# Modulated residual block with linear recurrent unit, gated delta rule and feed-forward

A Trainium2 kernel in Tile, and a series of changes to it. Each change is traced through the code, then its result is given.

The kernel streams the first 4096 columns of the modulation weights through TensorE in 32 pieces, turns the sums into per-column scales and shifts, and forms normalised, feature-major inputs for a context of 256 rows and a latent of 512 rows. Projection tiles are accumulated in PSUM and handed to `evac` generators, which feed a linear recurrent unit (`lru_ctx`, `lru_lat`, `lru_y`) and a gated delta rule (`Group.run`). These generators are Python tasks interleaved by `slot`; a yield places no instruction and marks where other tasks may place theirs. SBUF pages come from tag `pg` (29 slots), `ld` (5), `q8` (8), `A` (7), `S` (4) and `macc` (1), and every `bank()` from one tag of 8 PSUM slots. Semaphores and slot releases follow from the recorded reads and writes of each tile; gate values, products and keys pass through DRAM tiles such as `gateD` and `prodD`.

## The inputs

The reference program's inputs, by name, type and shape:

~~~text
x: float32 [1, 512, 2048]
c: float32 [1, 2048]
ctx: float32 [1, 256, 2048]
c_ctx: float32 [2048]
w_mod: float32 [1, 2048, 12288]
b_mod: float32 [1, 12288]
norm_w: float32 [1, 4, 2048]
w_in: float32 [1, 2048, 6176]
lru_conv_w: float32 [1, 4, 1024]
lru_conv_b: float32 [1, 1024]
lru_gate_w: float32 [1, 2, 2, 8, 128, 128]
lru_gate_b: float32 [1, 2, 2, 1024]
lru_lambda: float32 [1, 2, 1024]
gdn_conv_w: float32 [1, 4, 3072]
gdn_a_log: float32 [1, 2, 8]
gdn_dt_bias: float32 [1, 2, 8]
gdn_norm_w: float32 [1, 128]
w_out: float32 [1, 2048, 2048]
w_ff1: float32 [1, 2048, 8192]
w_ff2: float32 [1, 8192, 2048]
~~~

## The kernel

This version passes the check below. Parts that the changes do not touch are left out, as marked.

~~~python
import math
from contextlib import ExitStack
import concourse.bass as bass
import concourse.tile as tile
from concourse import mybir
F32 = mybir.dt.float32
F32R = mybir.dt.float32r
I32 = mybir.dt.int32
AF = mybir.ActivationFunctionType
ALU = mybir.AluOpType
AX = mybir.AxisListType
PSUM = bass.MemoryType.PSUM
DRAM = bass.MemoryType.DRAM
P = 128
D = 2048
KT = 16
LAT = 512
CTX = 256
H = 8
EPS = 1e-6
MAGIC = float(0x5F3759DF)
MAGICN = MAGIC - float(2 ** 22) - float(2 ** 31)
ET = mybir.EngineType
WIN = dict(zip((ET.PE, ET.SP, ET.Activation, ET.DVE, ET.Pool), (3, 3, 2, 1, 3)))
def build(tc, A, out, stop=None, dump=None):
    nc = tc.nc
    V, S, G, T, SP = nc.vector, nc.scalar, nc.gpsimd, nc.tensor, nc.sync
    es = ExitStack()
    with es:
        cp = es.enter_context(tc.tile_pool(name="const", bufs=1))
        wp = es.enter_context(tc.tile_pool(name="weights", bufs=2))
        pp = es.enter_context(tc.tile_pool(name="pages", bufs=29))
        ld_n = 5
        pg = ps = es.enter_context(tc.tile_pool(name="psum", bufs=8, space=PSUM))
        dp = es.enter_context(tc.tile_pool(name="dram", bufs=1, space=DRAM))
        cnt = [0]
        def nm(s):
            cnt[0] += 1
            return f"{s}_{cnt[0]}"
        def page(dt=F32, tag="pg", shape=(P, 512), bufs=None):
            kw = {} if bufs is None else {"bufs": bufs}
            return pp.tile(list(shape), dt, tag=tag, name=nm(tag), **kw)
        def bank(pool=None, tag="b"):
            return (pool or ps).tile([P, 512], F32, tag=tag, name=nm("bk"))
        def const(shape, dt, name):
            return cp.tile(list(shape), dt, name=name, tag=name)
        def tt(e, out, a, b, op):
            e.tensor_tensor(out=out, in0=a, in1=b, op=op)
        def stt(out, a, s, b, op0, op1):
            V.scalar_tensor_tensor(out=out, in0=a, scalar=s, in1=b, op0=op0, op1=op1)
        def split(src, hi, lo, lo_eng=None):
            S.copy(hi, src)
            tt(lo_eng or V, lo, src, hi.bitcast(F32), ALU.subtract)
        ident = const([P, P], F32, "ident")
        ones = const([P, P], F32, "ones")
        G.memset(ones, 1.0)
        def select(name, op, mult, patt, dt=F32):
            t = const([P, P], dt, name)
            G.affine_select(out=t, in_=ones, compare_op=op, fill=0.0, base=0,
                            pattern=[[patt, P]], channel_multiplier=mult)
            return t
        G.affine_select(out=ident, in_=ones, compare_op=ALU.is_equal, fill=0.0, base=0,
                        pattern=[[-1, P]], channel_multiplier=1)
        LE = select("LE", ALU.is_ge, -1, 1)
        GE = select("GE", ALU.is_ge, 1, -1)
        GT = select("GT", ALU.is_gt, 1, -1)
        LT = select("LT", ALU.is_gt, -1, 1)
        GTr = const([P, P], F32R, "GTr")
        LTr = const([P, P], F32R, "LTr")
        S.copy(GTr, GT)
        S.copy(LTr, LT)
        sel = const([4, 2], F32, "sel")
        G.affine_select(out=sel, in_=ones[:4, :2], compare_op=ALU.is_ge, fill=0.0, base=0,
                        pattern=[[-2, 2]], channel_multiplier=1)
        G.affine_select(out=sel, in_=sel, compare_op=ALU.is_ge, fill=0.0, base=1,
                        pattern=[[2, 2]], channel_multiplier=-1)
        def rows(ap):
            return ap.rearrange("(r p) -> r p", p=P)
        v1 = page(shape=(P, P), tag="pg")
        SP.dma_start(v1[0:16], rows(A["c"][0]))
        SP.dma_start(v1[16:32], rows(A["c_ctx"]))
        wmod = A["w_mod"][0].rearrange("(k p) f -> p k f", p=P)
        def quad(nm_, dt=F32R):
            return pp.tile([P, 4, 512], dt, tag="q8", name=nm(nm_), bufs=8)
        mpieces = [(f, kind, k) for f in range(4) for kind in range(2) for k in range(0, 16, 4)]
        mraw = {}
        def mload(j):
            if j < len(mpieces):
                f, kind, k = mpieces[j]
                col = kind * D + f * 512
                mraw[j] = quad("mr", F32)
                SP.dma_start(mraw[j], wmod[:, k:k + 4, col:col + 512])
        SP.dma_start(v1[32:128], rows(A["b_mod"][0]))
        for j in range(4):
            mload(j)
        v2 = page(shape=(P, P), tag="pg")
        SP.dma_start(v2[0:16], rows(A["norm_w"][0, 0]))
        SP.dma_start(v2[16:32], rows(A["norm_w"][0, 2]))
        SP.dma_start(v2[32:40], rows(A["lru_conv_b"][0]))
        SP.dma_start(v2[40:72], A["lru_conv_w"][0].rearrange("j (r p) -> (j r) p", p=P))
        SP.dma_start(v2[72:104], A["lru_gate_b"][0].rearrange("d g (r p) -> (d g r) p", p=P))
        SP.dma_start(v2[104:120], A["lru_lambda"][0].rearrange("d (r p) -> (d r) p", p=P))
        SP.dma_start(v2[120:121], A["gdn_norm_w"])
        v3 = page(shape=(P, P), tag="pg")
        SP.dma_start(v3[0:96], A["gdn_conv_w"][0].rearrange("j (r p) -> (j r) p", p=P))
        alog = const([P, 32], F32, "alog")
        SP.dma_start(alog[:, 0:16], A["gdn_a_log"].rearrange("o d h -> o (d h)").to_broadcast([P, 16]))
        SP.dma_start(alog[:, 16:32], A["gdn_dt_bias"].rearrange("o d h -> o (d h)").to_broadcast([P, 16]))
        c1 = const([P, P], F32, "c1")
        c2 = const([P, P], F32, "c2")
        c3 = const([P, 96], F32, "c3")
        for src, n, dst in ((v1, 128, c1), (v2, 121, c2), (v3, 96, c3)):
            b = bank()
            T.transpose(b[:, :n], src[:n, :], ident[:n, :n])
            V.tensor_copy(dst[:, :n], b[:, :n])
        bmod = c1[:, 32:128]
        nw0, nw2 = c2[:, 0:16], c2[:, 16:32]
        cvb = c2[:, 32:40]
        cvw = c2[:, 40:72].rearrange("p (j r) -> p j r", j=4)
        gdw = c3.rearrange("p (j r) -> p j r", j=4)
        gnw = c2[:, 120:121]
        sc_t = const([P, 32], F32, "sc_t")
        silc = const([P, 32], F32, "silc")
        S.activation(sc_t, c1[:, 0:32], AF.Tanh, scale=0.5)
        stt(silc, sc_t, 1.0, c1[:, 0:32], ALU.add, ALU.mult)
        V.tensor_scalar_mul(silc, silc, 0.5)
        cst = const([P, 16, 4], F32R, "cst")
        for j in range(2):
            src = silc[:, 16 * j:16 * j + 16]
            V.tensor_copy(cst[:, :, 2 * j], src)
            tt(V, cst[:, :, 2 * j + 1], src, cst[:, :, 2 * j].bitcast(F32), ALU.subtract)
        sm = es.enter_context(tc.tile_pool(name="small", bufs=4))
        def rsqrt(x, w):
            y = sm.tile([P, 16], I32, tag="rq_y", name=nm("rqy"))[:, :w]
            t = sm.tile([P, 16], F32, tag="rq_t", name=nm("rqt"))[:, :w]
            V.tensor_scalar(out=y, in0=x.bitcast(I32), scalar1=-0.5, scalar2=MAGIC, op0=ALU.mult, op1=ALU.add)
            yf = y.bitcast(F32)
            for _ in range(3):
                stt(t, yf, -0.5, yf, ALU.mult, ALU.mult)
                tt(V, t, t, x, ALU.mult)
                stt(yf, t, 1.5, yf, ALU.add, ALU.mult)
            return yf
        def softplus(dst, x, w):
            def st(n):
                return sm.tile([P, 128], F32, tag="sp_" + n, name=nm("sp" + n), bufs=1)[:, :w]
# ... lines 146 to 160 left out
        def rnorm(parts):
            acc = sm.tile([P, 4], F32, tag="acc", name=nm("acc"))
            for q in range(4):
                junk = page()
                S.activation(junk, parts[q], AF.Square, accum_out=acc[:, q:q + 1])
            return rfin(acc)
        def rfin(acc):
            h = sm.tile([P, 1], F32, tag="ms", name=nm("ms"))
            y = sm.tile([P, 1], I32, tag="rc_y", name=nm("rcy"))
            t = sm.tile([P, 1], F32, tag="rc_t", name=nm("rct"))
# ... lines 171 to 177 left out
            return yf
        def load_normed(src, t):
            xs = [page(tag="ld", bufs=ld_n) for _ in range(4)]
            for q in range(4):
                SP.dma_start(xs[q], src[0, t * P:(t + 1) * P, q * 512:(q + 1) * 512])
            r = rnorm(xs)
            res = []
            for q in range(4):
                o = page()
                V.tensor_scalar(out=o, in0=xs[q], scalar1=r, scalar2=0.0, op0=ALU.mult, op1=ALU.add)
                res.append(o)
            return res
        def v4(t):
            return t.rearrange("p (u i) -> p u i", i=P)
        def transp(src):
            b = bank()
            for i in range(4):
                T.transpose(b[:, i * P:(i + 1) * P], src[:, i * P:(i + 1) * P], ident)
            return b
        def to_fm(src, hi, lo, sc4, sh4):
            b = transp(src)
            x = page()
            sh = [P, 4, P]
            tt(V, v4(x), v4(b), sc4.unsqueeze(2).to_broadcast(sh), ALU.mult)
            tt(V, v4(x), v4(x), sh4.unsqueeze(2).to_broadcast(sh), ALU.add)
            if not isinstance(hi, list):
                hi, lo = [hi], [lo]
            n = 4 // len(hi)
            for i, (h, l) in enumerate(zip(hi, lo)):
                xv = v4(x)[:, i * n:(i + 1) * n, :]
                S.copy(h, xv)
                tt(G, l, xv, h.bitcast(F32), ALU.subtract)
        xctx = [load_normed(A["ctx"], t) for t in range(2)]
        def wpiece(src, nk, cols, eng=(V, V)):
            r = wp.tile([P, 1024], F32, tag="wr", name=nm("wr"), bufs=3)
            rv = r[:, :nk * cols].rearrange("p (k f) -> p k f", f=cols)
            SP.dma_start(rv, src)
            res = []
            n = nk * cols // 2
            for i in range(2):
                h = wp.tile([P, 512], F32R, tag="wh", name=nm("wh"), bufs=3)
                l = wp.tile([P, 512], F32R, tag="wl", name=nm("wl"), bufs=3)
                split(r[:, i * n:(i + 1) * n], h[:, :n], l[:, :n], eng[i])
                hv, lv = (x[:, :n].rearrange("p (k f) -> p k f", f=cols) for x in (h, l))
                res += [(hv[:, k, :], lv[:, k, :]) for k in range(nk // 2)]
            return res
        scol = const([P, 2, 16], F32, "scol")
        shc = const([P, 2, 16], F32, "shc")
        A_BUFS = 7
        def hctx(f):
            if f < 3:
                return [page(F32R, shape=(P, 2, 256)) for _ in range(2)]
            x = pp.tile([P, 4, 256], F32R, tag="A", name=nm("Hc"), bufs=A_BUFS)
            return [x[:, 0:2], x[:, 2:4]]
        Hc = [(hctx(f), hctx(f)) for f in range(4)]
        def mod_cols(f, kind, pm):
            mrow = page()[:4]
            V.tensor_copy(mrow, pm[:4, :])
            yield
            b = bank()
            bv = b[:, 0:8].rearrange("p (k j) -> p k j", j=2)
            for k in range(4):
                T.matmul(bv[:, k, :], mrow[:, k * P:(k + 1) * P], sel, start=True, stop=True)
            dst = (shc, scol)[kind][:, :, 4 * f:4 * f + 4]
            bm = bmod[:, kind * 16 + 4 * f:kind * 16 + 4 * f + 4]
            for j in range(2):
                tt(V, dst[:, j, :], bv[:, :, j], bm, ALU.add)
                if kind == 1:
                    stt(dst[:, j, :], dst[:, j, :], 1.0, nw0[:, 4 * f:4 * f + 4], ALU.add, ALU.mult)
            if kind == 1:
                for t in range(2):
                    yield
                    ts_ = slice(t * P, (t + 1) * P)
                    to_fm(xctx[t][f], [x[:, :, ts_] for x in Hc[f][0]], [x[:, :, ts_] for x in Hc[f][1]],
                          scol[:, 1, 4 * f:4 * f + 4], shc[:, 1, 4 * f:4 * f + 4])
        late = []
        for j, (f, kind, k0) in enumerate(mpieces):
            if k0 == 0:
                pm = bank(pg)
            r = mraw.pop(j)
            h, l = quad("mh"), quad("ml")
            for i in range(0, 4, 2):
                S.copy(h[:, i:i + 2], r[:, i:i + 2])
            for i in range(4):
                tt(G if i == 2 else V, l[:, i], r[:, i], h[:, i].bitcast(F32), ALU.subtract)
            mload(j + 4)
            for i in range(4):
                k = k0 + i
                T.matmul(pm[:4, :], cst[:, k, :], h[:, i], start=k == 0, stop=False)
                T.matmul(pm[:4, :], cst[:, k, :], l[:, i], start=False, stop=k == 15)
            for g in list(late):
                if next(g, 0) == 0:
                    late.remove(g)
            if k0 == 12:
                late.append(mod_cols(f, kind, pm))
                next(late[-1])
        while late:
            for g in list(late):
                if next(g, 0) == 0:
                    late.remove(g)
        Hl = [(quad("Hlh"), quad("Hll")) for _ in range(4)]
        hgb = const([P, 4, 8], F32, "hgb")
        V.tensor_scalar_mul(hgb, c2[:, 72:104].rearrange("p (g r) -> p g r", g=4), 0.5)
        nlam = sm.tile([P, 16], F32, tag="nlam", name="nlam", bufs=1)
        V.tensor_scalar_mul(nlam, c2[:, 104:120], -1.0)
        sp1 = const([P, 16], F32, "sp1")
        softplus(sp1, nlam, 16)
# ... lines 285 to 296 left out
        for e in range(2):
            mrow = sm.tile([P, 4], F32, tag="mrow", name=nm("mrow"), bufs=1)
            V.tensor_reduce(mrow, iv[:, e], AX.X, ALU.add)
            V.tensor_reduce(mpar[:, e:e + 1], mrow, AX.X, ALU.add)
        prodD = dp.tile([D, 512], F32, name="prodD")
# ... lines 302 to 306 left out
        LRU_MAX = [1]
        class Task:
            def __init__(self, gen, order=0, rate=None, prio=0):
                self.gen, self.order, self.rate, self.credit, self.wait, self.done = gen, order, rate, 0.0, 0, False
                self.urgent, self.prio = False, prio
            def step(self):
                try:
                    v, a, self.wait = next(self.gen)
                    budget[0] -= v
                    budget[1] -= a
                    self.credit -= v
                except StopIteration:
                    self.done = True
        def spawn(gen, order, rate=None, prio=0):
            t = Task(gen, order, rate, prio)
            tasks.append(t)
            return t
        def slot(part=1):
# ... lines 325 to 334 left out
            for t in sorted(tasks, key=lambda t: t.prio):
# ... lines 336 to 340 left out
                if t.wait > 0:
                    t.wait -= 1
                    continue
                while t.wait == 0 and not t.done and (t.credit > 0 if t.rate else t.urgent or (budget[0] > FILL if t.order == 3 else min(budget) > 0)):
                    t.step()
                if t.done:
                    tasks.remove(t)
        def finish(t):
            while not t.done:
                t.step()
            for l in (tasks, evacs):
                if t in l:
                    l.remove(t)
        def flush():
            while evacs:
                finish(evacs[0])
        NOSYNC = mybir.DependencyInfo(mybir.DependencyClass.NoSync, mybir.DependencyReason.DATA)
        marks = [{}]
        seen = [0]
        def boundary():
# ... lines 361 to 365 left out
            for i in ins[seen[0]:]:
# ... lines 367 to 371 left out
                if ref is not None:
                    tc.add_manual_dep(i, ref, NOSYNC, reason="window")
# ... lines 374 to 376 left out
        class Feed:
            def __init__(self, pieces):
                self.pieces, self.raws, self.parts, self.c = pieces, {}, {}, 0
                for j in range(3):
                    self.load(j)
                for c in range(3):
                    self.split(c)
            def load(self, j):
                if j < len(self.pieces):
                    src, nk, cols, _ = self.pieces[j]
                    r = wp.tile([P, 1024], F32, tag="wr", name=nm("wr"), bufs=3)[:, :nk * cols]
                    SP.dma_start(r.rearrange("p (k f) -> p k f", k=nk), src)
                    self.raws[j] = r
            def split(self, c):
# ... lines 391 to 395 left out
                h = wp.tile([P, 512], F32R, tag="wh", name=nm("wh"), bufs=3)[:, :n]
                l = wp.tile([P, 512], F32R, tag="wl", name=nm("wl"), bufs=3)[:, :n]
# ... lines 398 to 402 left out
            def get(self):
                return self.parts.pop(self.c)
            def next(self):
                self.split(self.c + 3)
                self.c += 1
        def run_tiles(ds):
            for d in ds:
# ... lines 410 to 414 left out
                for q in range(4):
# ... lines 416 to 427 left out
                    if n == LAT or q % 2:
                        slot()
                        boundary()
        def taps(dst, src, w, n):
            for j, (o0, o1, i0, i1) in ((0, (2, n, 0, n - 2)), (1, (1, n, 0, n - 1)), (3, (0, n - 1, 1, n))):
                stt(dst[:, o0:o1], src[:, i0:i1], w[j], dst[:, o0:o1], ALU.mult, ALU.add)
# ... lines 434 to 436 left out
        gateD = dp.tile([16, P, 512], F32, name="gateD")
        def lru_x(h, n):
            w = [cvw[:, j, h:h + 1] for j in range(4)]
            def evac(pt):
                xr = page()[:, :n]
                xc = page()[:, :n]
                if n == LAT:
                    S.copy(xc.rearrange("p (c r) -> p c r", r=8), pt.rearrange("p (r c) -> p c r", c=64))
                else:
                    S.copy(xc, pt[:, :n])
                S.activation(xr, xc, AF.Identity, scale=w[2], bias=cvb[:, h:h + 1])
                taps(xr, xc, w, n)
                yield 1.7, 0.9, 0
                spawn(*((lru_lat(h, xr), 1, None, PL[h]) if n == LAT else (lru_ctx(h, xr), 1, None, PU)))
            return evac
        def lru_split(h, xr):
            n = xr.shape[-1]
            gw = page(tag="ld", bufs=ld_n)
            SP.dma_start(gw.rearrange("p (q j) -> p q j", q=4), gwD[:, :, h].rearrange("d g i j -> i (d g) j"))
            yield 0, 0, 2 * H0
            gh, gl = page(F32R), page(F32R)
            split(gw, gh, gl, G)
            xp = page(F32R)
            if n == LAT:
                xh, xl = xp, page(F32R)
            else:
                xh, xl = xp[:, :n], xp[:, n:]
            split(xr, xh, xl, G)
            def gate(b, q):
                sl = slice(q * P, (q + 1) * P)
                T.matmul(b, gh[:, sl], xh, start=True, stop=False)
                T.matmul(b, gh[:, sl], xl, start=False, stop=False)
                T.matmul(b, gl[:, sl], xh, start=False, stop=True)
            return gate
        def lru_ctx(h, xr):
            n = CTX
            gate = yield from lru_split(h, xr)
            yield 0, 0.9, 2 * H0
            th = []
            for g in range(2):
                b = bank()
                t = page()
                for d in range(2):
                    gate(b[:, d * n:(d + 1) * n], 2 * d + g)
                for d in range(2):
                    S.activation(t[:, d * n:(d + 1) * n], b[:, d * n:(d + 1) * n], AF.Tanh,
                                 bias=hgb[:, 2 * d + g, h:h + 1], scale=0.5)
                th.append(t)
            yield 0, 1.5, 0
            tr, ti = th
            a = page()
            for d in range(2):
                sl = slice(d * n, (d + 1) * n)
                S.activation(a[:, sl], tr[:, sl], AF.Exp, bias=sp4[:, d, h:h + 1], scale=sp4[:, d, h:h + 1])
                S.activation(tr[:, sl], tr[:, sl], AF.Tanh, bias=sp2[:, d, h:h + 1], scale=sp2[:, d, h:h + 1])
            S.activation(tr, tr, AF.Sqrt)
            tv = ti.rearrange("p (d n) -> p d n", d=2)
            stt(tv, tv, 1.0, xr.unsqueeze(1).to_broadcast([P, 2, n]), ALU.add, ALU.mult)
            yield 0.6, 2.6, H0
            stt(tr, a, 1.0, tr, ALU.add, ALU.mult)
            stt(ti, tr, 0.5, ti, ALU.mult, ALU.mult)
            yield 1.3, 0, 0
            V.tensor_tensor_scan(ti[:, :n], a[:, :n], ti[:, :n], 0.0, ALU.mult, ALU.add)
            V.tensor_copy(lst[:, h, 0:1], ti[:, n - 1:n])
            u1, a1 = ti[:, n:], a[:, n:]
            V.tensor_tensor_scan(u1[:, ::-1], a1[:, ::-1], u1[:, ::-1], 0.0, ALU.mult, ALU.add)
# ... lines 503 to 505 left out
        def lru_lat(h, xr):
# ... lines 507 to 532 left out
            while h not in ldone:
                yield 0, 0, H0
            for d in range(2):
                init = lst[:, h, d:d + 1]
                u, v = ti[d], a[d]
                if d == 0:
                    V.tensor_tensor_scan(u, v, u, init, ALU.mult, ALU.add)
                else:
                    V.tensor_tensor_scan(u[:, ::-1], v[:, ::-1], u[:, ::-1], init, ALU.mult, ALU.add)
            res = ti
            del tr, a
            while h not in gy:
                yield 0, 0, H0
            t = page(tag="ld", bufs=ld_n)
            SP.dma_start(t, gateD[h])
            yield 1.4, 0, 0
            tt(V, res[0], res[0], res[1], ALU.add)
            yield 0.6, 0, H0
            pr = res[1]
            stt(pr.rearrange("p (r c) -> p r c", c=64), res[0].rearrange("p (c r) -> p r c", r=8), 0.5,
                t.rearrange("p (r c) -> p r c", c=64), ALU.mult, ALU.mult)
            yield 0.6, 0, H0
            SP.dma_start(prodD[h * P:(h + 1) * P, :], pr)
            ready.add(h)
            yield 0, 0, 0
        def lru_y(h):
            def evac(py):
                x, t = page(), page()
                S.copy(x, py)
                S.activation(t, py, AF.Square)
                V.tensor_scalar(out=t, in0=t, scalar1=0.044715, scalar2=1.0, op0=ALU.mult, op1=ALU.add)
                tt(V, t, t, x, ALU.mult)
                yield 1, 1, H0
                S.activation(t, t, AF.Tanh, scale=math.sqrt(2.0 / math.pi))
                stt(t, t, 1.0, x, ALU.add, ALU.mult)
                yield 0.6, 0.5, H0
                SP.dma_start(gateD[h], t)
                gy.add(h)
                yield 0, 0, 0
            return evac
        def gates(n, res):
            NT = n // P
            W = 16 * NT
            def evac(pt):
                gf = page()
                V.tensor_copy(gf[:32, :n], pt[:32, :n])
                yield 0.5, 0, 0
                b = bank()
                for t in range(NT):
                    T.transpose(b[:, t * 32:(t + 1) * 32], gf[:32, t * P:(t + 1) * P], ident[:32, :32])
                key = "L" if n == LAT else "C"
                raw = page(shape=(P, 32, NT))
                V.tensor_copy(raw, b[:, :32 * NT].rearrange("p (t q) -> p q t", q=32))
                bt = const([P, W], F32, "bt" + key)
                rb = raw.rearrange("p q t -> p (q t)")
                S.activation(bt, rb[:, :W], AF.Tanh, scale=0.5)
                V.tensor_scalar(out=bt, in0=bt, scalar1=0.5, scalar2=0.5, op0=ALU.mult, op1=ALU.add)
                gx = raw[:, 16:32, :]
                tt(V, gx, gx, alog[:, 16:32].unsqueeze(2).to_broadcast([P, 16, NT]), ALU.add)
                gg = page(shape=(P, 16, NT))
                g2 = gg.rearrange("p q t -> p (q t)")
                softplus(g2, rb[:, W:2 * W], W)
                tt(V, gg, gg, nea.unsqueeze(2).to_broadcast([P, 16, NT]), ALU.mult)
                gh = const([P, W], F32R, "gh" + key)
                gl = const([P, W], F32R, "gl" + key)
                V.tensor_copy(gh, g2)
                tt(V, gl, g2, gh.bitcast(F32), ALU.subtract)
                yield 3.1, 0.3, H0
                b = bank()
                hw = W // 2
                for i, (m, c0) in enumerate(((LE, 0), (GE, hw), (GT, 0), (LT, hw))):
                    T.matmul(b[:, i * hw:(i + 1) * hw], m, g2[:, c0:c0 + hw], start=True, stop=True)
                T.matmul(b[:, 2 * W:3 * W], ones, g2, start=True, stop=True)
                ex = const([P, 3, W], F32, "ex" + key)
                S.activation(ex.rearrange("p a w -> p (a w)"), b[:, :3 * W], AF.Exp)
                neg = const([P, W], F32, "neg" + key)
                V.tensor_scalar_mul(neg, ex[:, 0, :], -1.0)
                tt(V, ex[:, 1, :], ex[:, 1, :], bt, ALU.mult)
                yield 0.2, 0.2, H0
                res.update(bt=bt, gh=gh, gl=gl, eg=ex[:, 0, :], tl=ex[:, 1, :], cd=ex[:, 2, :], neg=neg, NT=NT)
            return evac
        Sst = [page(tag="S", bufs=4) for _ in range(4)]
        def sumsq(src, dst):
            sq = page()
            for i in range(4):
                S.activation(v4(sq)[:, i, :], v4(src)[:, i, :], AF.Square, accum_out=dst[:, i:i + 1])
        def normed2(us, scale):
            bs = [transp(u) for u in us]
            ss = sm.tile([P, 8], F32, tag="ss", name=nm("ss"))
# ... lines 622 to 641 left out
        def blk(t, b, cols, w):
            return t[32 * b:32 * b + 32, :, cols:cols + w]
        def h0g(g):
            return 2 + g.h0 // 2 if g.lat else g.h0 // 4
        class Group:
            def __init__(self, h0, gt, lat):
                self.h0, self.gt, self.lat = h0, gt, lat
                self.n = LAT if lat else CTX
                self.hl = hl_lat if lat else hl_ctx
                npg = 1 if lat else 2
                self.hp = [[h0 + npg * p + i for i in range(npg)] for p in range(2)]
                self.cv = {}
                self.KT, self.QT, self.vk = None, None, None
            def tiles(self):
                res = []
                for kind in ((0, 2, 1) if self.lat else (2, 1)):
                    for p in range(2):
                        for i, h in enumerate(self.hp[p]):
                            res.append(dict(col=2048 + 1024 * kind + h * P, m=P, n=self.n, hl=self.hl,
                                            evac=self.evac(kind, p, i, h)))
                return res
            def evac(self, kind, p, i, h):
                def f(pt):
                    n = self.n
                    if i == 0:
                        self.cv[kind, p] = page()
                    cv = self.cv[kind, p]
                    w = [gdw[:, j, 8 * kind + h:8 * kind + h + 1] for j in range(4)]
                    dst = cv[:, i * n:(i + 1) * n]
                    raw = page()[:, :n]
                    S.copy(raw, pt[:, :n])
                    S.activation(dst, raw, AF.Copy, scale=w[2])
                    taps(dst, raw, w, n)
                    yield 1.7, 1, 0
                    if i < len(self.hp[p]) - 1:
                        return
                    th = page()
                    S.activation(th, cv, AF.Tanh, scale=0.5)
                    stt(cv, th, 1.0, cv, ALU.add, ALU.mult)
                    yield 0.6, 0.5, H0
                    if kind == 2:
                        b = transp(cv)
                        v = page()
                        S.activation(v, b, AF.Copy, scale=0.5)
                        yield 0, 0.5, H0
                        if self.vk is None:
                            self.vk = [dp.tile([2, P, 512], F32, tag="vkD", name=nm("vkD"), bufs=6) for _ in range(2)]
                        SP.dma_start(self.vk[0][p], v)
                    elif p == 1:
                        u = [self.cv[kind, 0], self.cv[kind, 1]]
                        if kind == 0:
                            self.QT = [x[1] for x in (yield from normed2(u, P ** -0.5))]
                        else:
                            r = yield from normed2(u, 1.0)
                            self.KT = [x[1] for x in r]
                            for p_ in range(2):
                                SP.dma_start(self.vk[1][p_], r[p_][0])
                            del r
                            yield 0, 1, 0
                            self.task = spawn(self.run(), 0, None, PG[h0g(self)])
                return f
            def run(self):
# ... lines 704 to 706 left out
                NT = gt["NT"]
# ... lines 708 to 712 left out
                Ab = [pp.tile([P, 8, P], F32, tag="A", name=nm("A"), bufs=A_BUFS) for _ in range(2)]
                if lat:
                    ptD = dp.tile([2, 2, P, 512], F32, tag="ptD", name=nm("ptD"), bufs=3)
                sh4 = [P, 4, P]
                for p in range(2):
                    rr, dts = [], []
                    for d in range(2):
# ... lines 720 to 722 left out
                        for u in range(4):
                            S.activation(v4(rh)[:, u, :], mk, AF.Copy, scale=gt["gh"][:, o + u:o + u + 1].bitcast(F32))
                            G.tensor_scalar(out=v4(rl)[:, u, :], in0=mk, scalar1=gt["gl"][:, o + u:o + u + 1].bitcast(F32),
                                            scalar2=0.0, op0=ALU.mult, op1=ALU.add)
                        rr.append((rh, rl))
                        yield 0, 1.2, 0
                    for d in range(2):
                        o = off[d][p]
                        mk = (LE, GE)[d]
                        bD = bank()
                        tri = (GTr, LTr)[d]
                        T.matmul(bD, tri, rr[d][0], start=True, stop=False)
                        T.matmul(bD, tri, rr[d][1], start=False, stop=True)
                        dt = page()
                        S.activation(dt, bD, AF.Exp)
                        for u in range(4):
                            stt(v4(dt)[:, u, :], v4(dt)[:, u, :], gt["bt"][:, o + u:o + u + 1], mk, ALU.mult, ALU.mult)
                        dts.append(dt)
                        yield 1.1, 0.5, 0
                    del rr
                    fm = self.KT[p]
                    bG = bank()
                    for u in range(4):
                        s = slice(u * P, (u + 1) * P)
                        T.matmul(bG[:, s], fm[:, s], fm[:, s], start=True, stop=True)
                    if lat:
                        bQ = bank()
                        for u in range(4):
                            s = slice(u * P, (u + 1) * P)
                            T.matmul(bQ[:, s], fm[:, s], self.QT[p][:, s], start=True, stop=True)
                    for d in range(2):
                        tt(V, Ab[d][:, 4 * p:4 * p + 4, :], v4(dts[d]), v4(bG), ALU.mult)
# ... lines 755 to 763 left out
                    del dts
                Cm = page(shape=(P, 16, 32))
                for b in range(4):
                    sb = slice(32 * b, 32 * b + 32)
                    S.copy(Cm[sb, 0:8], blk(Ab[0], b, 32 * b, 32))
                    V.transpose(Cm[sb, 8:16], blk(Ab[1], b, 32 * b, 32))
                yield 1.4, 1.3, 0
                while not afree[1]:
                    yield 0, 0, H0
                afree[1] -= 1
                L = pp.tile([P, 32, 32], F32, tag="A", name=nm("L"), bufs=A_BUFS)
                cv_ = Cm.rearrange("p u i -> p i u").unsqueeze(2).to_broadcast([P, 32, 2, 16])
                for i in range(2):
                    V.transpose(L[:, 16 * i:16 * i + 16].rearrange("p i (e j) -> p i e j", e=2), cv_[:, 16 * i:16 * i + 16])
                Lr = L.rearrange("p i j -> p j i")
                Wt = page(shape=(P, 16, 32))
                tmp = page(shape=(P, 16, 32))
                wf = Wt.rearrange("p j i -> p (j i)")
                G.memset(Wt, 0.0)
                for e in range(2):
                    V.tensor_scalar(out=wf[:, e:512:34], in0=ones[:, 0:16], scalar1=mpar[:, e:e + 1], scalar2=0.0,
                                    op0=ALU.mult, op1=ALU.add)
                yield 1.6, 0, 0
                for l in range(31):
                    nr = l // 2 + 1
                    sh = [P, nr, 31 - l]
                    tt(V, tmp[:, :nr, l + 1:], Wt[:, :nr, l:l + 1].to_broadcast(sh), Lr[:, l:l + 1, l + 1:].to_broadcast(sh),
                       ALU.mult)
                    tt(V, Wt[:, :nr, l + 1:], Wt[:, :nr, l + 1:], tmp[:, :nr, l + 1:], ALU.subtract)
                    if l % 4 == 3:
                        yield 1.4, 0, 0
                afree[1] += 1
                Yc = page(shape=(P, 16, 32))
                YT = page(shape=(P, 16, 32))
                V.transpose(YT.rearrange("p u (r e) -> p r e u", e=2), Wt.rearrange("p r (e u) -> p r e u", e=2))
# ... lines 799 to 810 left out
                def pairs(d):
                    return ((0, 1), (2, 3)) if d == 0 else ((1, 0), (3, 2))
                def sl32(i):
                    return slice(32 * i, 32 * i + 32)
# ... lines 815 to 853 left out
                if lat:
                    O = [page() for _ in range(2)]
                def fetch(src, st, s):
                    r = v4(page())
                    for d in range(2):
# ... lines 859 to 944 left out
                ss = sm.tile([P, 8], F32, tag="ss", name=nm("ss"))
# ... lines 946 to 950 left out
                for p in range(2):
                    tt(V, v4(O[p]), v4(O[p]), r[:, 4 * p:4 * p + 4].unsqueeze(2).to_broadcast(sh4), ALU.mult)
                yield 1.3, 0, H0
                while any(h0 + p not in szs for p in range(2)):
                    yield 0, 0, H0
                sz = []
                for p in range(2):
                    sz.append(page(tag="ld", bufs=ld_n))
                    SP.dma_start(sz[p], gateD[8 + h0 + p])
                for p in range(2):
                    b = transp(O[p])
                    oT = page()
                    S.activation(oT, b, AF.Copy, scale=gnh)
                    self.oT.append(oT)
                yield 0, 1.2, H0
                for p in range(2):
                    tt(V, self.oT[p], self.oT[p], sz[p], ALU.mult)
                del sz
                yield 1.2, 0, 0
                for p in range(2):
                    SP.dma_start(prodD[1024 + (h0 + p) * P:1024 + (h0 + p + 1) * P, :], self.oT[p])
                    ready.add(8 + h0 + p)
        szs = set()
        cdone = set()
        ready = set()
        def z_evac(h):
            def f(pz):
                x, sz = page(), page()
                S.copy(x, pz)
                S.activation(sz, pz, AF.Tanh, scale=0.5)
                stt(sz, sz, 1.0, x, ALU.add, ALU.mult)
                yield 0.6, 1, H0
                SP.dma_start(gateD[8 + h], sz)
                szs.add(h)
                yield 0, 0, 0
            return f
        def lat_h():
            for t in range(4):
                xs = load_normed(A["x"], t)
                yield 2.5, 0.4, H0
                for q in range(4):
                    ts_ = slice(t * P, (t + 1) * P)
                    to_fm(xs[q], Hl[q][0][:, :, ts_], Hl[q][1][:, :, ts_], scol[:, 0, 4 * q:4 * q + 4],
                          shc[:, 0, 4 * q:4 * q + 4])
                    yield 1.3, 0.5, 0
        accD = dp.tile([16, P, 512], F32, name="accD")
        modok = set()
        def modacc(chunk, f, after=None):
# ... lines 999 to 1003 left out
            for k in range(17):
# ... lines 1005 to 1008 left out
                if k > 0:
                    stt(acc, q.pop(0), silc[:, k - 1:k], acc, ALU.mult, ALU.add)
                    if after is not None:
                        tc.add_manual_dep(nc.cur_bb.bb.instructions[-1], after, NOSYNC, reason="order")
# ... lines 1013 to 1015 left out
        def modload(chunk, f):
            a = page(tag="ld", bufs=ld_n)
            SP.dma_start(a, accD[4 * (chunk - 2) + f])
            return a
        def modrow(chunk, nrow):
# ... lines 1021 to 1030 left out
            return res
        def modcol(chunk, dst):
            for f in range(4):
                a = modload(chunk, f)
                b = bank()
                for i in range(4):
                    T.matmul(b[:, i:i + 1], a[:, i * P:(i + 1) * P], ones[:, 0:1], start=True, stop=True)
                V.tensor_copy(dst[:, 4 * f:4 * f + 4], b[:, 0:4])
        ORD = "ckcccucc cccccFzc ccculuyu uycuuymu Lgxggggg ggggggyg yzxgyggg xxgyyxxg gggxggzx zzzzz".replace(" ", "")
        URG, RATE_V, RATE_A, MOD_RATE = True, 2.8, 2.2, 0.7
        H0, H1, H2, H3 = 1, 1, 1, 1
        PG = (2, 2, 2, 2, 2, 2)
        PL = (-1, -1, -3, 1, -3, -1, -1, -1)
        PU, PO, NA, FILL = -1, (-1, -2, 1), 3, 0.0
        afree = [2, 1]
        def T_(col, n, ev, m=P):
            return dict(col=col, m=m, n=n, hl=hl_lat if n == LAT else hl_ctx, evac=ev)
        gC, gL = {}, {}
        lh = spawn(lat_h(), 2, None, PO[0])
        C = [Group(4 * g, gC, False) for g in range(2)]
        GR = [Group(2 * g, gL, True) for g in range(4)]
        def mods(chunks, after=None):
            for ch in chunks:
                for f in range(4):
                    yield from modacc(ch, f, after)
        modtask = []
        def set_rate(r):
            if modtask:
                modtask[0].rate = r or None
        def more_a():
            afree[0] += NA - 2
        def set_lru(n):
            LRU_MAX[0] = n
        X = lambda h, n: T_(h * P, n, lru_x(h, n))
# ... lines 1065 to 1080 left out
        KO, NLATE, NSP, NH, PC = (0, 2, 4, 6, 8, 10, 14, 12), 2, 3, 2, 1
# ... lines 1082 to 1104 left out
        x1D = dp.tile([LAT, D], F32, name="x1D")
        def big4(i):
            if i < 3:
                xs = [pp.tile([P, 1024], F32, tag="A", name=nm("big"), bufs=A_BUFS) for _ in range(2)]
                return [xs[c // 2][:, c % 2 * 512:c % 2 * 512 + 512] for c in range(4)]
            return [page(tag="S", bufs=4) for _ in range(4)]
        HF = []
# ... lines 1112 to 1140 left out
        def prep(tp, m1, accs):
# ... lines 1142 to 1145 left out
            for t in range(2):
# ... lines 1147 to 1151 left out
                acc = sm.tile([P, 4], F32, tag="acc", name=nm("acc"))
# ... lines 1153 to 1172 left out
        def m_keep(bk, c, m1):
            for t in range(2):
                S.copy(m1[t][c], bk[t])
            yield 0, 1.2, 0
# ... lines 1177 to 1188 left out
        def project(tp):
            M = {}
# ... lines 1191 to 1208 left out
            accs = [sm.tile([P, 4], F32, tag="acc", name=nm("acc")) for _ in range(2)]
# ... lines 1210 to 1238 left out
        def flush_slots(l):
            while l:
                slot()
                boundary()
# ... lines 1243 to 1250 left out
        NB = 16
        act = [None] * NB
        def ff1_act(bk, t, ah, al):
            S.activation(t, bk, AF.Relu)
            tt(V, t, t, t, ALU.mult)
            split(t, ah, al)
# ... lines 1257 to 1300 left out
        def ff2_mm(o, b, t, k, h, l):
            ah, al = act[b][k][t]
            T.matmul(o, ah, h, start=k == 0, stop=False)
            T.matmul(o, al, h, start=False, stop=False)
            T.matmul(o, ah, l, start=False, stop=k == 3)
        def ff2_add(b, t, c, bk):
            if b == 0:
                V.tensor_copy(acc[t][c], bk)
            else:
                tt(V, acc[t][c], acc[t][c], bk, ALU.add)
# ... lines 1311 to 1343 left out
        for c in range(4):
            h8, l8 = quad("w2h"), quad("w2l")
            for k0 in range(0, 4, 2):
                r = wp.tile([P, 1024], F32, tag="wr", name=nm("wr"), bufs=3)
# ... lines 1348 to 1351 left out
        for t in range(4):
            fa = sm.tile([P, 4], F32, tag="acc", name=nm("acc"))
# ... lines 1354 to 1367 left out
def kernel(**inputs):
# ... lines 1369 to 1373 left out
    for name, v in inputs.items():
        a = np.ascontiguousarray(v)
        arrays["in_" + name] = a
        args[name] = nc.dram_tensor("in_" + name, a.shape, mybir.dt.from_np(a.dtype), kind="ExternalInput").ap()
    out = nc.dram_tensor("out_0", (1, LAT, D), F32, kind="ExternalOutput").ap()
# ... lines 1379 to 1383 left out
~~~

## The check

Each version is built for the chip and then run in the instruction-level simulator with its race detector on. The run must end, and the outputs must be finite and agree with the reference within bounds. A version can fail by a data race (a PSUM bank conflict among them), a semaphore race, a deadlock, NaN or inf, wrong values, a read of memory that it has not written, or a refusal by the build. The simulator fills memory that was never written with NaN and refuses most reads of bytes that still belong to an earlier tile. Tile gives a tile its slot at its first write; tiles of one tag take their slots in the order in which the code first writes them, while other ready work may be reordered; a deadlock over slots is found when the kernel is built.

## Change 1, to the kernel above

~~~diff
--- before.py
+++ after.py
@@ -69,11 +69,6 @@
         LTr = const([P, P], F32R, "LTr")
         S.copy(GTr, GT)
         S.copy(LTr, LT)
-        sel = const([4, 2], F32, "sel")
-        G.affine_select(out=sel, in_=ones[:4, :2], compare_op=ALU.is_ge, fill=0.0, base=0,
-                        pattern=[[-2, 2]], channel_multiplier=1)
-        G.affine_select(out=sel, in_=sel, compare_op=ALU.is_ge, fill=0.0, base=1,
-                        pattern=[[2, 2]], channel_multiplier=-1)
         def rows(ap):
             return ap.rearrange("(r p) -> r p", p=P)
         v1 = page(shape=(P, P), tag="pg")
@@ -91,28 +86,17 @@
                 mraw[j] = quad("mr", F32)
                 SP.dma_start(mraw[j], wmod[:, k:k + 4, col:col + 512])
         SP.dma_start(v1[32:128], rows(A["b_mod"][0]))
-        for j in range(4):
+        MB = 8
+        for j in range(MB):
             mload(j)
-        v2 = page(shape=(P, P), tag="pg")
-        SP.dma_start(v2[0:16], rows(A["norm_w"][0, 0]))
-        SP.dma_start(v2[16:32], rows(A["norm_w"][0, 2]))
-        SP.dma_start(v2[32:40], rows(A["lru_conv_b"][0]))
-        SP.dma_start(v2[40:72], A["lru_conv_w"][0].rearrange("j (r p) -> (j r) p", p=P))
-        SP.dma_start(v2[72:104], A["lru_gate_b"][0].rearrange("d g (r p) -> (d g r) p", p=P))
-        SP.dma_start(v2[104:120], A["lru_lambda"][0].rearrange("d (r p) -> (d r) p", p=P))
-        SP.dma_start(v2[120:121], A["gdn_norm_w"])
-        v3 = page(shape=(P, P), tag="pg")
-        SP.dma_start(v3[0:96], A["gdn_conv_w"][0].rearrange("j (r p) -> (j r) p", p=P))
-        alog = const([P, 32], F32, "alog")
-        SP.dma_start(alog[:, 0:16], A["gdn_a_log"].rearrange("o d h -> o (d h)").to_broadcast([P, 16]))
-        SP.dma_start(alog[:, 16:32], A["gdn_dt_bias"].rearrange("o d h -> o (d h)").to_broadcast([P, 16]))
         c1 = const([P, P], F32, "c1")
         c2 = const([P, P], F32, "c2")
         c3 = const([P, 96], F32, "c3")
-        for src, n, dst in ((v1, 128, c1), (v2, 121, c2), (v3, 96, c3)):
+        def columns(src, n, dst):
             b = bank()
             T.transpose(b[:, :n], src[:n, :], ident[:n, :n])
             V.tensor_copy(dst[:, :n], b[:, :n])
+        columns(v1, 128, c1)
         bmod = c1[:, 32:128]
         nw0, nw2 = c2[:, 0:16], c2[:, 16:32]
         cvb = c2[:, 32:40]
@@ -124,11 +108,24 @@
         S.activation(sc_t, c1[:, 0:32], AF.Tanh, scale=0.5)
         stt(silc, sc_t, 1.0, c1[:, 0:32], ALU.add, ALU.mult)
         V.tensor_scalar_mul(silc, silc, 0.5)
-        cst = const([P, 16, 4], F32R, "cst")
-        for j in range(2):
-            src = silc[:, 16 * j:16 * j + 16]
-            V.tensor_copy(cst[:, :, 2 * j], src)
-            tt(V, cst[:, :, 2 * j + 1], src, cst[:, :, 2 * j].bitcast(F32), ALU.subtract)
+        cst = const([P, 16, 2], F32, "cst")
+        V.tensor_copy(cst, silc.rearrange("p (j k) -> p k j", j=2))
+        alog = const([P, 32], F32, "alog")
+        vs = []
+        def small_loads():
+            v2 = page(shape=(P, P), tag="pg")
+            SP.dma_start(v2[0:16], rows(A["norm_w"][0, 0]))
+            SP.dma_start(v2[16:32], rows(A["norm_w"][0, 2]))
+            SP.dma_start(v2[32:40], rows(A["lru_conv_b"][0]))
+            SP.dma_start(v2[40:72], A["lru_conv_w"][0].rearrange("j (r p) -> (j r) p", p=P))
+            SP.dma_start(v2[72:104], A["lru_gate_b"][0].rearrange("d g (r p) -> (d g r) p", p=P))
+            SP.dma_start(v2[104:120], A["lru_lambda"][0].rearrange("d (r p) -> (d r) p", p=P))
+            SP.dma_start(v2[120:121], A["gdn_norm_w"])
+            v3 = page(shape=(P, P), tag="pg")
+            SP.dma_start(v3[0:96], A["gdn_conv_w"][0].rearrange("j (r p) -> (j r) p", p=P))
+            SP.dma_start(alog[:, 0:16], A["gdn_a_log"].rearrange("o d h -> o (d h)").to_broadcast([P, 16]))
+            SP.dma_start(alog[:, 16:32], A["gdn_dt_bias"].rearrange("o d h -> o (d h)").to_broadcast([P, 16]))
+            vs.extend([(v2, 121, c2), (v3, 96, c3)])
         sm = es.enter_context(tc.tile_pool(name="small", bufs=4))
         def rsqrt(x, w):
             y = sm.tile([P, 16], I32, tag="rq_y", name=nm("rqy"))[:, :w]
@@ -207,6 +204,7 @@
                 xv = v4(x)[:, i * n:(i + 1) * n, :]
                 S.copy(h, xv)
                 tt(G, l, xv, h.bitcast(F32), ALU.subtract)
+        small_loads()
         xctx = [load_normed(A["ctx"], t) for t in range(2)]
         def wpiece(src, nk, cols, eng=(V, V)):
             r = wp.tile([P, 1024], F32, tag="wr", name=nm("wr"), bufs=3)
@@ -231,13 +229,13 @@
             return [x[:, 0:2], x[:, 2:4]]
         Hc = [(hctx(f), hctx(f)) for f in range(4)]
         def mod_cols(f, kind, pm):
-            mrow = page()[:4]
-            V.tensor_copy(mrow, pm[:4, :])
+            mrow = page()[:2]
+            V.tensor_copy(mrow, pm[:2, :])
             yield
             b = bank()
             bv = b[:, 0:8].rearrange("p (k j) -> p k j", j=2)
             for k in range(4):
-                T.matmul(bv[:, k, :], mrow[:, k * P:(k + 1) * P], sel, start=True, stop=True)
+                T.matmul(bv[:, k, :], mrow[:, k * P:(k + 1) * P], ident[:2, :2], start=True, stop=True)
             dst = (shc, scol)[kind][:, :, 4 * f:4 * f + 4]
             bm = bmod[:, kind * 16 + 4 * f:kind * 16 + 4 * f + 4]
             for j in range(2):
@@ -255,16 +253,12 @@
             if k0 == 0:
                 pm = bank(pg)
             r = mraw.pop(j)
-            h, l = quad("mh"), quad("ml")
-            for i in range(0, 4, 2):
-                S.copy(h[:, i:i + 2], r[:, i:i + 2])
             for i in range(4):
-                tt(G if i == 2 else V, l[:, i], r[:, i], h[:, i].bitcast(F32), ALU.subtract)
-            mload(j + 4)
-            for i in range(4):
-                k = k0 + i
-                T.matmul(pm[:4, :], cst[:, k, :], h[:, i], start=k == 0, stop=False)
-                T.matmul(pm[:4, :], cst[:, k, :], l[:, i], start=False, stop=k == 15)
+                T.matmul(pm[:2, :], cst[:, k0 + i, :], r[:, i], start=k0 + i == 0, stop=k0 + i == 15)
+            mload(j + MB)
+            if j == 2:
+                while vs:
+                    columns(*vs.pop(0))
             for g in list(late):
                 if next(g, 0) == 0:
                     late.remove(g)
~~~

The modulation matmuls use unsplit F32 weights and a two-column `cst`, eight `mraw` pieces are loaded ahead, and the small parameter loads and their transposes move later. Two things are to be checked: whether each `mload(j + MB)` obtains a `q8` slot whose earlier piece has been fully read, and whether `c2`, `c3` and `alog` are written before their first readers, including `nw0` in `mod_cols`.

Tag `q8` has 8 slots and `mpieces` has 4 × 2 × 4 = 32 entries. The preload writes pieces 0 to 7, one slot each, and with `mh` and `ml` gone nothing else takes the tag inside the loop. Pass `j` places four matmuls that read `r[:, 0]` to `r[:, 3]`, then `mload(j + MB)`. Piece `j + 8` therefore takes the slot of piece `j`, and its DMA waits on those four reads, which need only `cst`, `r` and `pm`. The eight tiles of `Hl` follow pieces 24 to 31 in the same way. `cst[:, k, j]` holds column 16j + k of `silc`, so rows 0 and 1 of `pm` are complete sums and `ident[:2, :2]` transposes them unchanged.

`small_loads()` places the loads of `v2`, `v3` and `alog` ahead of the loop, and `columns` writes `c2` and `c3` at `j == 2`. The first `mod_cols` with `kind == 1` is created at `j == 7`, stops at its first yield, and reads `nw0` at `j == 8`. `hgb`, `gdw` and `alog` are read after the loop. Every writer precedes its readers.

Verdict: it passes the check.

Result: the version passed the check.

## Change 2, to the kernel above

~~~diff
--- before.py
+++ after.py
@@ -472,18 +472,18 @@
             n = CTX
             gate = yield from lru_split(h, xr)
             yield 0, 0.9, 2 * H0
-            th = []
+            tr, ti = page(), page()
             for g in range(2):
                 b = bank()
-                t = page()
+                t = b if g else tr
                 for d in range(2):
                     gate(b[:, d * n:(d + 1) * n], 2 * d + g)
                 for d in range(2):
                     S.activation(t[:, d * n:(d + 1) * n], b[:, d * n:(d + 1) * n], AF.Tanh,
                                  bias=hgb[:, 2 * d + g, h:h + 1], scale=0.5)
-                th.append(t)
-            yield 0, 1.5, 0
-            tr, ti = th
+            stt(ti.rearrange("p (d n) -> p d n", d=2), b.rearrange("p (d n) -> p d n", d=2), 1.0,
+                xr.unsqueeze(1).to_broadcast([P, 2, n]), ALU.add, ALU.mult)
+            yield 0.7, 1.5, 0
             a = page()
             for d in range(2):
                 sl = slice(d * n, (d + 1) * n)
~~~

In `lru_ctx` the second `Tanh` is written back into its PSUM bank `b`, and a new `stt` before the yield forms `ti` from `b` and `xr`. Two things are to be checked: whether the add of 1.0 and multiply by `xr` reach `ti` exactly once over the whole function, and whether `b` holds both halves' finished sums before the in-place `Tanh` and the `stt` read it.

The new `stt` writes `ti` = (`b` + 1.0) * `xr`, where `b` holds the Tanh of the second gate. Further down, outside the changed lines, the function still runs `tv = ti.rearrange("p (d n) -> p d n", d=2)` and `stt(tv, tv, 1.0, xr.unsqueeze(1).to_broadcast([P, 2, n]), ALU.add, ALU.mult)`. `tv` is a view of the same `ti`. After both, `ti` holds ((tanh + 1)·xr + 1)·xr. With tanh = 0 and xr = 2 the intended value is 2, and `ti` holds 6.

The second place is in order: six matmuls, three per half, precede the two Tanh on `b`, the second `start=True` leaves the first half's data in place, and the `stt` depends on both Tanh writes.

The doubled step decides. `ti` is scaled by `tr` and 0.5, scanned, and the last column of its forward half is copied by `V.tensor_copy(lst[:, h, 0:1], ti[:, n - 1:n])`. `lru_lat` starts its scan from `init = lst[:, h, d:d + 1]` and its product goes to `prodD`, so the latent output is computed from wrong initial states.

Verdict: it gives wrong values.

Result: the version gave wrong values.

~~~text
output 0 (1, 512, 2048): relative error 1.212e+00 (under 2e-2 is asked for); farthest at (0, 365, 1154): 34.278202056884766 for -12.71249771118164
~~~

## Change 3, on top of change 1

~~~diff
--- before.py
+++ after.py
@@ -770,10 +770,10 @@
                 for i in range(2):
                     V.transpose(L[:, 16 * i:16 * i + 16].rearrange("p i (e j) -> p i e j", e=2), cv_[:, 16 * i:16 * i + 16])
                 Lr = L.rearrange("p i j -> p j i")
-                Wt = page(shape=(P, 16, 32))
+                wf = bank()
+                Wt = wf.rearrange("p (j i) -> p j i", i=32)
                 tmp = page(shape=(P, 16, 32))
-                wf = Wt.rearrange("p j i -> p (j i)")
-                G.memset(Wt, 0.0)
+                V.memset(wf, 0.0)
                 for e in range(2):
                     V.tensor_scalar(out=wf[:, e:512:34], in0=ones[:, 0:16], scalar1=mpar[:, e:e + 1], scalar2=0.0,
                                     op0=ALU.mult, op1=ALU.add)
@@ -954,13 +954,10 @@
                 for p in range(2):
                     b = transp(O[p])
                     oT = page()
-                    S.activation(oT, b, AF.Copy, scale=gnh)
+                    stt(oT, b, gnh, sz[p], ALU.mult, ALU.mult)
                     self.oT.append(oT)
-                yield 0, 1.2, H0
-                for p in range(2):
-                    tt(V, self.oT[p], self.oT[p], sz[p], ALU.mult)
                 del sz
-                yield 1.2, 0, 0
+                yield 1.4, 0, 0
                 for p in range(2):
                     SP.dma_start(prodD[1024 + (h0 + p) * P:1024 + (h0 + p + 1) * P, :], self.oT[p])
                     ready.add(8 + h0 + p)
@@ -969,11 +966,10 @@
         ready = set()
         def z_evac(h):
             def f(pz):
-                x, sz = page(), page()
-                S.copy(x, pz)
+                sz = page()
                 S.activation(sz, pz, AF.Tanh, scale=0.5)
-                stt(sz, sz, 1.0, x, ALU.add, ALU.mult)
-                yield 0.6, 1, H0
+                stt(sz, sz, 1.0, pz, ALU.add, ALU.mult)
+                yield 0.7, 0.6, H0
                 SP.dma_start(gateD[8 + h], sz)
                 szs.add(h)
                 yield 0, 0, 0
~~~

`Wt` moves into a PSUM bank cleared by VectorE, the `gnh` scale and `sz` product merge into one `stt`, and `z_evac` reads `pz` directly. Two things are to be checked: whether the bank behind `wf` can stay held across the yields until the transpose into `YT` while other tasks take banks, and whether `stt(oT, b, gnh, sz[p], ...)` gives the former product from valid operands.

`afree = [2, 1]`, and `more_a` changes only entry 0. A `run` passes `while not afree[1]`, takes the single token before `L`, and returns it after the 31 passes, with no yield between that and `V.transpose(YT...)`. Only one task at a time is in this stretch, so one `wf` of eight banks is held over the first yield and the seven at `l % 4 == 3`. Its instructions are all VectorE: a memset of 512 columns, two strided writes of 16 elements, two `tt` per pass and the transpose. Their other operands are in SBUF: `tmp` and `YT` take pages, as before, and none takes a bank, so the slot returns without needing another. The clear left GpSimd, which the Trainium skill's page "PSUM — Partial Sum Buffer" bars from PSUM, and each `tt` has one PSUM input. `z_evac` finishes with `pz` before its yield.

`stt(oT, b, gnh, sz[p], ALU.mult, ALU.mult)` computes (b · gnh) · sz, the former two steps. `b` is the finished transpose in PSUM, and `sz[p]` in SBUF is filled by the DMA placed above, after `szs` contains the head. The `stt` waits on both.

Verdict: it passes the check.

Result: the version passed the check.

## Change 4, to the kernel above

~~~diff
--- before.py
+++ after.py
@@ -545,9 +545,7 @@
                 yield 0, 0, H0
             t = page(tag="ld", bufs=ld_n)
             SP.dma_start(t, gateD[h])
-            yield 1.4, 0, 0
-            tt(V, res[0], res[0], res[1], ALU.add)
-            yield 0.6, 0, H0
+            yield 0, 0, H0
             pr = res[1]
             stt(pr.rearrange("p (r c) -> p r c", c=64), res[0].rearrange("p (c r) -> p r c", r=8), 0.5,
                 t.rearrange("p (r c) -> p r c", c=64), ALU.mult, ALU.mult)
@@ -557,14 +555,12 @@
             yield 0, 0, 0
         def lru_y(h):
             def evac(py):
-                x, t = page(), page()
-                S.copy(x, py)
-                S.activation(t, py, AF.Square)
-                V.tensor_scalar(out=t, in0=t, scalar1=0.044715, scalar2=1.0, op0=ALU.mult, op1=ALU.add)
-                tt(V, t, t, x, ALU.mult)
-                yield 1, 1, H0
+                t = page()
+                S.activation(t, py, AF.Square, scale=math.sqrt(0.044715))
+                stt(t, t, 1.0, py, ALU.add, ALU.mult)
+                yield 0.7, 0.6, H0
                 S.activation(t, t, AF.Tanh, scale=math.sqrt(2.0 / math.pi))
-                stt(t, t, 1.0, x, ALU.add, ALU.mult)
+                stt(t, t, 1.0, py, ALU.add, ALU.mult)
                 yield 0.6, 0.5, H0
                 SP.dma_start(gateD[h], t)
                 gy.add(h)
~~~

In `lru_lat` the `tt` that adds `res[1]` to `res[0]` is removed along with a yield, and `lru_y` works from `py` in PSUM on both sides of its first yield. Two things are to be checked: whether the product written to `pr` contains the results of both scan directions, and whether `py` keeps its bank until the last `stt` without blocking banks written meanwhile.

In `lru_lat` the loop over `d` runs one scan per direction in place: forward into `ti[0]`, and backward through `u[:, ::-1]` into `ti[1]`. `res = ti`, so `res[0]` and `res[1]` hold the two directions separately. The deleted `tt(V, res[0], res[0], res[1], ALU.add)` was the line that joined them. Now `pr = res[1]` follows without it, and the `stt` computes `res[0]` · 0.5 · `t` and writes it into `pr`. `res[1]` is no input of that instruction; its contents are overwritten unread. `SP.dma_start(prodD[h * P:(h + 1) * P, :], pr)` then stores a product with the forward direction only, for every head `h`.

`lru_y` holds. Square with `scale=math.sqrt(0.044715)` and the `stt` by `py` give x + 0.044715x³, and the last `stt` gives (tanh + 1) · x. Over the yield, `py` waits only on a Tanh and an `stt` that use `t` and take no bank, so its slot comes free.

All accesses in `lru_lat` are ordered and all bytes written, so no race is met; the first 1024 rows of `prodD` lack the backward recurrence and the output is wrong.

Verdict: it gives wrong values.

Result: the version gave wrong values.

~~~text
output 0 (1, 512, 2048): relative error 5.460e-01 (under 2e-2 is asked for); farthest at (0, 477, 1838): -12.695255279541016 for 5.25876522064209
~~~
